# A change to a kernel

A Trainium2 kernel in raw Bass. Each change is traced through the code before it is run; then its result is given, and at the end why.

## The inputs

From the reference program:

~~~python
D_MODEL = 1024
BATCH = 1
SEQ = 1024
DEPTH = 2
DEC_BATCH = 8
DEC_SEQ = 4
PAST_LEN = 2048
PAGE_SIZE = 128
N_MIXERS = 4
GROUP_W = D_MODEL // N_MIXERS
HEAD_DIM = 64
N_HEADS = GROUP_W // HEAD_DIM
CONV_W = 3
DIL_PAIRS = ((128, 1), (512, 4), (2048, 16))
DIL_BLOCK = 128
MAX_WINDOW = 2048
DSA_TOPK = 256
DSA_QBLOCK = 128
IDX_HEADS = 4
IDX_DIM = 32
CHUNK = 128
GMLP_GROUPS = 4
ROPE_THETA = 500000.0
ROPE_FRAC = 4
D_FF = -(-8 * D_MODEL // (3 * 256)) * 256
EPS = 1e-6
SPLIT_SIZES = (GROUP_W,) * 9 + (IDX_HEADS * IDX_DIM, IDX_DIM, IDX_HEADS) + (GROUP_W,) * 2
PROJ_COLS = sum(SPLIT_SIZES)
ATTN_SCALE = HEAD_DIM ** -0.5
kernel_name = "hymba_conv_dilated_dsa_gmlp_step"
_drawn_inputs = setup_inputs
def setup_inputs(seed: int = 0) -> dict:
    key = jax.random.key(seed)
    ks = jax.random.split(key, 24)
    n_pages = PAST_LEN // PAGE_SIZE
    n_pool = (5 * DEC_BATCH * n_pages) // 4
    wb = min(MAX_WINDOW, PAST_LEN)
    def nrm(k, shape, s=1.0):
        return s * jax.random.normal(k, shape, jnp.float32)
    perm = jax.random.permutation(ks[8], n_pool)
    page_table = perm[:DEC_BATCH * n_pages].reshape(DEC_BATCH, n_pages).astype(jnp.int32)
    return {
        "x_prompt": nrm(ks[0], (BATCH, SEQ, D_MODEL)),
        "x_sample": nrm(ks[1], (DEC_BATCH, DEC_SEQ, D_MODEL)),
        "cache_conv_a": nrm(ks[2], (DEPTH, DEC_BATCH, CONV_W - 1, GROUP_W)),
        "cache_k_b": nrm(ks[3], (DEPTH, DEC_BATCH, wb, N_HEADS, HEAD_DIM)),
        "cache_v_b": nrm(ks[4], (DEPTH, DEC_BATCH, wb, N_HEADS, HEAD_DIM)),
        "cache_k_c": nrm(ks[5], (DEPTH, n_pool, PAGE_SIZE, N_HEADS, HEAD_DIM)),
        "cache_v_c": nrm(ks[6], (DEPTH, n_pool, PAGE_SIZE, N_HEADS, HEAD_DIM)),
        "cache_kidx_c": nrm(ks[7], (DEPTH, n_pool, PAGE_SIZE, IDX_DIM)),
        "page_table": page_table,
        "w_in": nrm(ks[9], (DEPTH, D_MODEL, PROJ_COLS), D_MODEL ** -0.5),
        "conv_w_a": nrm(ks[10], (DEPTH, CONV_W, GROUP_W), 0.5),
        "ln_g_d": 1.0 + nrm(ks[11], (DEPTH, GROUP_W), 0.05),
        "ln_b_d": nrm(ks[12], (DEPTH, GROUP_W), 0.02),
        "w_s_d": nrm(ks[13], (DEPTH, GMLP_GROUPS, CHUNK, CHUNK), CHUNK ** -0.5),
        "b_s_d": 1.0 + nrm(ks[14], (DEPTH, GMLP_GROUPS, CHUNK), 0.1),
        "w_o": nrm(ks[15], (DEPTH, D_MODEL, D_MODEL), D_MODEL ** -0.5),
        "w_gate": nrm(ks[16], (DEPTH, D_MODEL, D_FF), D_MODEL ** -0.5),
        "w_up": nrm(ks[17], (DEPTH, D_MODEL, D_FF), D_MODEL ** -0.5),
        "w_down": nrm(ks[18], (DEPTH, D_FF, D_MODEL), D_FF ** -0.5),
        "g_pre_mix": 1.0 + nrm(ks[19], (DEPTH, D_MODEL), 0.05),
        "g_post_mix": 1.0 + nrm(ks[20], (DEPTH, D_MODEL), 0.05),
        "g_pre_ffn": 1.0 + nrm(ks[21], (DEPTH, D_MODEL), 0.05),
        "g_post_ffn": 1.0 + nrm(ks[22], (DEPTH, D_MODEL), 0.05),
    }
def setup_inputs(seed=0):
    import zlib
    import numpy as np
    out = dict(_drawn_inputs(seed))
    spreads = {}
    factors = {'ln_b_d': 2.872}
    for name, (base, spread) in spreads.items():
        noise = np.random.default_rng([zlib.crc32(name.encode()), seed]).standard_normal(out[name].shape)
        drawn = base * np.exp(spread * noise) if base else spread * noise
        out[name] = __import__('jax').numpy.asarray(drawn.astype(out[name].dtype))
    for name, factor in factors.items():
        out[name] = (out[name] * factor).astype(out[name].dtype)
    return out
~~~

## The kernel

This version passes the check below. Parts that the changes do not touch are left out, as marked.

~~~python
from contextlib import ExitStack, contextmanager
import numpy as np
import concourse.bass as bass
from concourse import mybir
ALU = mybir.AluOpType
ACT = mybir.ActivationFunctionType
AX = mybir.AxisListType
F32 = mybir.dt.float32
BF16 = mybir.dt.bfloat16
I32 = mybir.dt.int32
F32R = mybir.dt.float32r
P = 128
D = 1024
DEPTH = 2
SEQ = 1024
DB, DT = 8, 4
# ... lines 17 to 20 left out
GW = 256
NH, HD = 4, 64
IXH, IXD = 4, 32
TOPK = 256
FF = 2816
EPS = 1e-6
SCALE = HD ** -0.5
THETA = 500000.0
NEG = -1e30
SLOTS = [7, 6, 3, 2, "s", 5, 4]
N_COUNTED = 4
MASKED = ["s", 7, 6, 5, 4, 3, 2]
KC = D // P
FC = FF // P
NS = DB * DT
TILES = SEQ // P + 1
PT = SEQ // P
T = SEQ + NS
TH = T // 3
# ... lines 40 to 49 left out
CT = PAGES
# ... lines 51 to 53 left out
PAGES_AT = 170720
# ... lines 55 to 61 left out
def cols(n):
    return slice(n * P, n * P + tok(n))
# ... lines 64 to 68 left out
def constants():
# ... lines 70 to 78 left out
    hb, hh, ht = row // 32 + 4 * (row // 16 % 2), row // DT % NH, row % DT
# ... lines 80 to 82 left out
    key = np.concatenate([far, near])
# ... lines 84 to 120 left out
def program(nc, io):
    nc.disable_value_cache = True
    with ExitStack() as es:
# ... lines 124 to 132 left out
        def phase():
            with ExitStack() as st:
                c.phase_sems = []
                c.layer_sem = lambda name: c.phase_sems.append(st.enter_context(nc.semaphore(name + c.tag))) or c.phase_sems[-1]
# ... lines 137 to 143 left out
        c.ps = es.enter_context(nc.psum_tensor("ps", [P, NBANK, 512], F32))
# ... lines 145 to 153 left out
        c.act_hi = sb("act_hi", [P, KC, T], F32R)
        c.hT = nc.alloc_sbuf_tensor_at("hT", [P, KC, T], F32, offset=c.act_at)
        c.m_at = nc.sbuf_base
        c.mT = sb("mT", [P, KC, T])
# ... lines 158 to 172 left out
def load_x(c, st):
    nc, io, ps, xT, hT = c.nc, c.io, c.ps, c.xT, c.hT
    PIECES = ((0, 3), (3, 6), (6, TILES))
    at = lambda p_: slice(PIECES[p_][0] * P, min(PIECES[p_][1] * P, T))
# ... lines 177 to 190 left out
    with nc.Block() as block:
        @block.sync
        def _(sp):
# ... lines 194 to 205 left out
            for p_, (_, end) in enumerate(PIECES):
                sp.wait_ge(kept_1, end)
                sp.wait_ge(kept_2, end)
                sp.dma_start(c.xpark.rearrange("p (k t) -> p k t", k=KC)[:, :, at(p_)], xT[:, :, at(p_)]).then_inc(c.x_parked if p_ < 2 else c.x_last_parked, 16)
# ... lines 210 to 219 left out
        def _(pe):
            def turn(*tiles):
# ... lines 222 to 249 left out
        def _(act):
            def keep_first(n):
                act.wait_ge(turned, 2 * n + 1)
                act.activation(xT[:, 0:4, cols(n)], ps[:, 2 * n % NB_TURN, :].rearrange("p (k t) -> p k t", k=4)[:, :, 0:tok(n)],
                               ACT.Copy).then_inc(kept_1, 1)
            def keep(*tiles):
                for n in tiles:
                    act.wait_ge(turned, 2 * n + 2)
                    act.activation(xT[:, 4:8, cols(n)], ps[:, (2 * n + 1) % NB_TURN, :].rearrange("p (k t) -> p k t", k=4)[:, :, 0:tok(n)],
                                   ACT.Copy).then_inc(kept_2, 1)
            def square(p_):
                act.wait_ge(kept_1, PIECES[p_][1])
                act.wait_ge(kept_2, PIECES[p_][1])
                for k in range(KC):
                    if KC * p_ + k >= W_SQ:
                        act.wait_ge(summed, KC * p_ + k - W_SQ + 1)
                    act.activation(sq[:, k % W_SQ, 0:wide(p_)], xT[:, k, at(p_)], ACT.Square).then_inc(squared, 1)
            def root(p_):
                act.wait_ge(summed, KC * p_ + KC)
                act.activation(rstd[:, p_ % 2, 0:wide(p_)], ps[:, 6, 0:wide(p_)], ACT.Sqrt, bias=c.eps[:, 0:1], scale=1.0 / D).then_inc(rooted, 1)
# ... lines 270 to 282 left out
        def _(dve):
            def keep(*tiles):
                for n in tiles:
                    dve.wait_ge(turned, 2 * n + 1)
                    dve.tensor_copy(xT[:, 0:4, cols(n)], ps[:, 2 * n % NB_TURN, :].rearrange("p (k t) -> p k t", k=4)[:, :, 0:tok(n)]).then_inc(kept_1, 1)
# ... lines 288 to 313 left out
    c.kT = {"b": c.xT[:, 0:2, :], "c": c.xT[:, 2:4, :]}
# ... lines 315 to 318 left out
    c.chunk = {"b": 2, "c": 4}
# ... lines 320 to 327 left out
def early_buffers(c, sem):
    at = [PAGES_AT]
    def place(name, shape):
        t = c.nc.alloc_sbuf_tensor_at(name, shape, F32, offset=at[0])
        at[0] += 4 * int(np.prod(shape[1:]))
        return t
    c.ki_in = place("ki_in", [P, PAST // 512, DB, P])
    c.W = place("w_in_slots", [P, 2, KC, GW])
    c.causal, c.new_ok = place("causal", [P, P]), place("new_ok", [NS, NS])
    c.rep_heads, c.sum_heads = place("rep_heads", [NS, P]), place("sum_heads", [P, NS])
    c.bounds = place("count_bounds", [P, 4, len(SLOTS)])
    assert at[0] == EARLY_END
    c.w_in = [sem(f"w_in{i}") for i in range(2)]
    c.ki_sem, c.const_in = [sem(f"ki_in{ch}") for ch in range(PAST // 512)], sem("ix_const_in")
    c.x_parked, c.x_last_parked = sem("x_parked"), sem("x_last_parked")
    c.early_sems = [*c.w_in, *c.ki_sem, c.const_in, c.x_parked, c.x_last_parked]
# ... lines 344 to 349 stand in the diff
    for a, w in BLOCKS[g]:
        sp.dma_start(c.W[:, g % 2, :, o:o + w], w_all[:, :, a:a + w]).then_inc(c.w_in[g % 2], 16)
        o += w
# ... lines 353 to 356 left out
def load_output_rows(c, sp, k):
    sp.dma_start(c.wo_raw[:, k, :], c.io["w_o"][c.l][k * P:(k + 1) * P, :]).then_inc(c.wo_in[k], 16)
# ... lines 359 to 366 left out
def mix_in(c, st):
    nc, io, ps, hT, l = c.nc, c.io, c.ps, c.hT, c.l
# ... lines 369 to 378 left out
    score = {n: sb(f"score_{n}", [P, (n + 1) * P])[:, :] for n in range(TOPK // P, PT)}
# ... lines 380 to 411 left out
    at = {x: slice(j, j + 1) for j, x in enumerate(SLOTS)}
# ... lines 413 to 476 left out
    before = [max((j for j in range(i) if bank[j] == bank[i]), default=None) for i in range(NU)]
# ... lines 478 to 490 left out
    with nc.Block() as block:
        @block.sync
        def _(sp):
# ... lines 494 to 498 left out
            for i, (g, n, _) in enumerate(units):
# ... lines 500 to 514 left out
                if i == SPREAD_AT:
                    sp.wait_ge(q["ki_turned"], HC)
                    sp.dma_start(ln_g, io["ln_g_d"][l].rearrange("(o n) -> o n", o=1).to_broadcast([P, GW])).then_inc(late_in, 16)
                    sp.dma_start(ln_b, io["ln_b_d"][l].rearrange("(o n) -> o n", o=1).to_broadcast([P, GW])).then_inc(late_in, 16)
# ... lines 519 to 528 left out
                if i == first[BV]:
                    sp.wait_ge(ln_done, TILES)
                    sp.dma_start(io["s_v_d"][l].rearrange("b t n -> (b t) n"), c.vn[:NS, PT, :]).then_inc(v_out, 16)
# ... lines 532 to 542 left out
        def _(pe):
            def project(i):
# ... lines 545 to 551 left out
                if g in ROWS:
# ... lines 553 to 557 left out
                    if n == PT:
                        pe.wait_ge(in_, NCONST)
                        pe.wait_ge(part_kept, ROWS.index(g) + 1)
# ... lines 561 to 569 left out
            def turn(r):
# ... lines 571 to 591 left out
            def turn_queries():
# ... lines 593 to 596 left out
                pe.matmul(ps[:, 3, P:P + IXH], rep_heads[:, :], c.wi[:NS, PT, :], start=True, stop=True).then_inc(q["ixq_turned"], 1)
# ... lines 598 to 625 left out
            def new_heads():
                pe.wait_ge(q["s_relu"], HC)
                pe.matmul(ps[:, 4, 0:NS], ixf[0:32, :], c.kiT[0:32, SEQ:T], start=True, stop=True).then_inc(q["s_heads"], 1)
# ... lines 629 to 642 left out
            def gate(x):
# ... lines 644 to 648 left out
                tiles = range(2 * x, min(2 * x + 2, TILES))
                for k in range(2):
                    if tiles[0] < PT:
                        out, bias = ps[:, 3, k * 2 * P:(k + 1) * 2 * P], b_pair[:, k, :, :].rearrange("p n t -> p (n t)")
                    else:
                        out = ps[:, 3, k * 2 * P:k * 2 * P + NS].rearrange("p (b t) -> p b t", b=DB)
                        bias = b_pair[:, k, 0, 0:DT].unsqueeze(1).to_broadcast([2, DB, DT])
# ... lines 656 to 701 left out
        def _(act):
            def unload(i):
                g, n, th = units[i]
                act.wait_ge(proj_done, i + 1)
                if g in ROWS:
                    m = tok(n)
                    if n == parts_at(g):
                        w = sum(x for _, x in blocks[g])
                        act.activation(part[:, 0:w], ps[:, bank[i], GW:GW + w], ACT.Copy).then_inc(part_kept, 1)
# ... lines 711 to 722 left out
                    act.activation(dst, src[:, 0:w], ACT.Copy).then_inc(freed_act, 1)
# ... lines 724 to 736 left out
            def root_left():
                act.wait_ge(left_sum, 1)
                act.activation(rstd_x, ps[:, 7, 0:wide], ACT.Sqrt, bias=c.eps[:, 0:1], scale=1.0 / D).then_inc(left_root, 1)
# ... lines 740 to 748 left out
            def copy_pages(ch):
# ... lines 750 to 752 left out
                act.activation(ki_t[:, :, :].rearrange("p (r e) t -> p r (e t)", r=4), ps[:, 4:8, 0:2 * P], ACT.Copy).then_inc(q["ki_copied"], 1)
            def count_step(j):
                act.wait_ge(q["cand"], j + 1)
                for x in by_act:
                    act.activation(junk[x], score[x], ACT.Sign, bias=cand[:rows[x], at[x]].bitcast(F32),
                                   accum_out=count[:rows[x], at[x]]).then_inc(q["counted"], 1)
            def unturn(r):
# ... lines 760 to 763 left out
                act.activation(dst, ps[:, turn_bank[r], 0:2 * P].rearrange("p (q t) -> p q t", q=2)[:, :, 0:m], ACT.Copy).then_inc(tp_freed, 1)
            def keep_gate(x):
                act.wait_ge(gated, x + 1)
                m = 2 * P if 2 * x + 1 < TILES else NS
                act.activation(c.mT[:, 6:8, 2 * x * P:2 * x * P + m], ps[:, 3, :].rearrange("p (k t) -> p k t", k=2)[:, :, 0:m],
                               ACT.Copy).then_inc(gate_kept, 1)
            def background(kind, j):
                if kind == "step":
                    count_step(j)
                elif kind == "end":
                    act.wait_ge(q["ended"], 1)
                    for x in MASKED:
                        act.activation(score[x], score[x], ACT.Copy, scale=sign[:rows[x], at[x]]).then_inc(q["unsigned"], 1)
                elif j:
                    make_mask(j - 1)
            def make_mask(j):
                x = MASKED[j]
                act.wait_ge(q["united"], j + 1)
                if x == "s":
                    act.activation(junk[x][:, 0:PAST].rearrange("p (h t n) -> p h t n", h=HC, t=4),
                                   score[x][:, 0:PAST].rearrange("p (h n t) -> p h t n", h=HC, t=4), ACT.Copy, bias=NEG, scale=-NEG)
                    act.activation(junk[x][:, PAST:], score[x][:, PAST:], ACT.Copy, bias=NEG, scale=-NEG).then_inc(q["mask"], 1)
                    return
                act.activation(junk[x], score[x], ACT.Copy, bias=NEG, scale=-NEG).then_inc(q["mask"], 1)
            done = 0
            for i in range(NU):
# ... lines 790 to 802 left out
                if i == LN_AT:
                    act.wait_ge(mv_done, TILES)
                    act.activation(ln_r[:, :], mv[:, :, 1], ACT.Sqrt, bias=c.eps[:, 0:1]).then_inc(ln_rooted, 1)
# ... lines 806 to 815 left out
        def _(pool):
# ... lines 817 to 821 left out
            for n in range(TILES):
                m = tok(n)
                pool.tensor_scalar(c.vn[:m, n, :], c.vn[:m, n, :], mv[:m, n, 0:1], ln_r[:m, n:n + 1],
                                   ALU.subtract, ALU.mult).then_inc(ln_1, 1)
# ... lines 826 to 833 left out
            for j, x in enumerate(MASKED):
                pool.wait_ge(q["sel"], j + 1)
                pool.tensor_tensor(score[x], score[x], junk[x], ALU.add).then_inc(q["united"], 1)
# ... lines 837 to 840 left out
        def _(dve):
# ... lines 842 to 876 left out
            def unload(r):
# ... lines 878 to 885 left out
                dve.tensor_copy(c.kiT[:, cols(n)], ps[:, 2, P:P + m]).then_inc(tp_freed, 1)
# ... lines 887 to 926 left out
            def sample_keep(ch):
# ... lines 928 to 930 left out
                else:
                    dve.tensor_copy(score["s"][:, ch * 512:(ch + 1) * 512], ps[:NS, 3, :]).then_inc(q["s_kept"], 1)
# ... lines 933 to 956 left out
            def search_step(j):
                k = BITS - 1 - j
                for x in by_dve:
                    steps[0] += 1
                    reach(x, cand[:, at[x]].bitcast(F32), count[:, at[x]]).then_inc(q["step"], 1)
# ... lines 962 to 987 left out
            def choose(j):
# ... lines 989 to 995 left out
                dve.scalar_tensor_tensor(out=X, in0=X, scalar=rank_max[:m, at[x]], in1=same, op0=ALU.is_le, op1=ALU.mult).then_inc(q["sel"], 1)
# ... lines 997 to 1027 left out
            def keep_state():
                dve.wait_ge(state_turned, 1)
                dve.tensor_copy(state_t, ps[:NST, 3, 0:GW]).then_inc(state_copied, 1)
            def multiply(i):
# ... lines 1032 to 1034 left out
                if g in (AB, DU):
# ... lines 1036 to 1038 left out
                    dve.tensor_tensor(x, x, ps[:, bank[i], 0:TH], ALU.mult).then_inc(freed_dve, 1)
# ... lines 1040 to 1128 left out
def attend(c, st):
    nc, io, ps, l = c.nc, c.io, c.ps, c.l
# ... lines 1131 to 1142 left out
    half_head, row_tok = sb("half_head", [P, 2, GW]), sb("row_tok", [P, NS])
    own_half = sb("own_half", [P, 2, GW])
    bias_b = sb("bias_b", [P, SEQ])
    S = sb("scores", [P, 2, 2, SEQ])
# ... lines 1147 to 1149 left out
    in_, scored, biased, maxed, exped, turned, unloaded, rep_done, valued, inv_kept, out_done = (
        s(f"at_{n}") for n in ("in", "scored", "biased", "maxed", "exped", "turned", "unloaded", "rep", "valued", "inv_kept", "out"))
    order = "cb"
    jobs = [(x, n, p) for x in order for n in reversed(range(PT)) for p in range(2)]
    J = len(jobs)
    pieces = [(j, a, min(512, (n + 1) * P - a)) for j, (x, n, p) in enumerate(jobs) for a in range(0, (n + 1) * P, 512)]
    pieces_of = [[i for i, (jj, _, _) in enumerate(pieces) if jj == j] for j in range(J)]
# ... lines 1157 to 1162 stand in the diff
    SS = {x: of_h(tiles[x] * P + NS) for x in "bc"}
    kt = of_h(2, QB, 2, 2 * P)
    kt_flat = flat[:, used[0] - 2 * QB * 4 * P:used[0]]
    PSs = {"c": kt_flat[:, 0:(CT + 1) * P].rearrange("p (n t) -> p n t", t=P),
           "b": kt_flat[:, (CT + 1) * P:(CT + BT + 2) * P].rearrange("p (n t) -> p n t", t=P)}
    smx, ssm, srs = ({x: sb(f"{n}_{x}", [P, 1]) for x in "bc"} for n in ("max_s", "sum_s", "inv_s"))
# ... lines 1169 to 1174 left out
    kitems = [(x, ci, a, nt, b) for x in order for ci, (a, nt) in enumerate(chunks[x]) for b in range(DB)]
    NK = len(kitems)
    items = [("k", *it) for it in kitems] + [("v", *it) for it in kitems]
    NQ = NK // QB
    NQ_C = len(chunks["c"]) * DB // QB
    names = ("const", "zero", "rep_16", "qf", "qz", "turned", "copied_act", "copied_dve", "qk", "spilt", "max", "exp", "inv", "p_turned", "p_act", "p_dve",
             "pv", "owned", "gathered", "out")
# ... lines 1182 to 1187 stand in the diff
    def loads_of(i):
        _, x, ci, a, nt, b = items[i]
        dst = slots[i % NSLOT].rearrange("p (t n) -> p t n", t=4)
# ... lines 1191 to 1196 left out
        before = [j for j in range(i % NSLOT, i + 1, NSLOT)]
# ... lines 1198 to 1201 left out
    def wait_slot(eng, i):
        if i >= NSLOT:
# ... lines 1204 to 1206 left out
            else:
                eng.wait_ge(q["pv"], (j - NK) // QB + 1)
    def scores_done(Q, hf):
        return 2 * Q + hf + 1 + (Q >= NQ_C)
    ALL_SCORES = 2 * NQ + 2
    def half(i, hf):
        nt = kitems[i][3]
        return 2 * hf, min(2, nt - 2 * hf)
    pgroups = [(x, a, min(4, tiles[x] - a)) for x in order for a in range(0, tiles[x], 4)]
# ... lines 1216 to 1222 stand in the diff
        sample.append((at, (kind, *arg)))
    halves = [(Q, hf, j) for Q in range(NQ) for hf in range(2) for j in range(0, QB, 2)]
    waiting = []
    for i, (Q, hf, j) in enumerate(halves):
# ... lines 1227 to 1233 stand in the diff
        if j == QB - 2:
            x, ci, _, _, b = kitems[QB * Q]
            todo = [("quad", Q, hf)]
            if b and hf:
                todo.append(("spill", x, ci))
            waiting.append((i, todo))
# ... lines 1240 to 1248 stand in the diff
        then("vgroup", g, dt=LOAD)
    for g in range(NPC, len(pgroups)):
        then("probs", g, dt=0.3)
    for g in range(2, NQ):
        then("vgroup", g, dt=LOAD * QB)
        if g == NQ_C:
            sample[-1:-1] = [(at, ("own", "c"))]
# ... lines 1256 to 1262 stand in the diff
        prompt.append((at * STRETCH, (kind, *arg)))
        at += cost
    for j in range(J + 2):
        for e, i in enumerate(pieces_of[j] if j < J else ()):
            if e == 1 and j >= 2:
                step("values", j - 2, cost=0.45 + 0.215 * (jobs[j - 2][1] + 1))
            step("score", i, cost=0.35 + 0.0017 * pieces[i][2])
        if j >= 2 and (j >= J or len(pieces_of[j]) == 1):
            step("values", j - 2, cost=0.45 + 0.215 * (jobs[j - 2][1] + 1))
        if 1 <= j <= J:
# ... lines 1273 to 1275 left out
        if 1 <= j <= J:
            mine = batches_of[j - 1]
            for e in range(0, len(mine), 2):
                step("turn", *mine[e:e + 2], cost=0.11 * sum(batches[b][3] for b in mine[e:e + 2]))
# ... lines 1280 to 1285 stand in the diff
            for dst, name in ((rep_rows[:, :], "rep_rows"), (bias_sb[:, :], "bias_sb"),
                              (half_head[:, :, :].rearrange("p u n -> p (u n)"), "half_head"), (row_tok[:, :], "row_tok")):
                sp.dma_start(dst, io[name]).then_inc(q["const"], 16)
# ... lines 1289 to 1298 left out
        def _(pool):
            for i in range(2 * NK):
                which, x, ci, _, _, b = items[i]
                if x == "c":
                    e = b * len(chunks["c"]) + ci
                    wait_slot(pool, i)
                    pool.indirect_dma_start(slots[i % NSLOT], None, pages[which],
# ... lines 1306 to 1311 stand in the diff
        def _(pe):
# ... lines 1313 to 1329 stand in the diff
            def values(j):
                x, n, p = jobs[j]
                pe.wait_ge(unloaded, batches_of[j][-1] + 1)
                if j:
                    pe.wait_ge(out_done, j)
                for t in range(n + 1):
                    for hh in range(2):
                        h = 2 * p + hh
                        pe.matmul(ps[64 * hh:64 * hh + 64, O_BANK, 0:P], c.v[x][:, t, h * HD:(h + 1) * HD], PTs[:, hh, t, :],
# ... lines 1339 to 1354 left out
            def quad(Q, hf):
# ... lines 1356 to 1359 left out
                if u == 0 and hf == 0:
                    pe.wait_ge(q["qz"], 2 * order.index(x) + 2)
# ... lines 1362 to 1381 left out
            def turn_probs(g):
                x, a, nt = pgroups[g]
                pe.wait_ge(q["exp"], order.index(x) + 1)
# ... lines 1385 to 1398 left out
                pe.wait_ge(q["p_dve"], n // 2)
            def value_group(g):
                x, ci, a, nt, b0 = kitems[QB * g]
# ... lines 1402 to 1420 stand in the diff
                xi = order.index(x)
                pe.wait_ge(q["const"], 64)
                pe.wait_ge(q["owned"], 2 * xi + 2)
# ... lines 1424 to 1430 stand in the diff
                if kind == "score":
                    score(*arg)
                elif kind == "turn":
                    for b in arg:
                        turn(b)
                elif kind == "values":
                    values(*arg)
                elif kind == "keys":
# ... lines 1439 to 1461 left out
        def _(act):
            def exps(j):
# ... lines 1464 to 1467 left out
                for hh in range(2):
                    row = S[:, j % 2, hh, 0:(n + 1) * P]
                    act.activation(row, row, ACT.Exp, bias=nmx[:, j % 2, hh:hh + 1], accum_out=sm[:, j % 2, hh:hh + 1]).then_inc(exped, 1)
            def unload(b):
                j, hh, a, nb = batches[b]
# ... lines 1473 to 1475 left out
                act.activation(PTs[:, hh, a:a + nb, :].rearrange("p b t -> p (b t)"), ps[:, 2 + b % 2, 0:nb * P], ACT.Copy).then_inc(unloaded, 1)
            def copy_keys(i, hf):
                Q, idx, dst, src = keys_of(i, hf)
                act.wait_ge(q["turned"], idx + 1)
# ... lines 1480 to 1485 stand in the diff
            def copy_probs(g):
                if g % 2:
# ... lines 1488 to 1492 left out
                act.activation(dst, src, ACT.Copy).then_inc(q["p_act"], 1)
            def keep_inverse(j):
# ... lines 1495 to 1497 left out
                act.activation(inv_cols[:, j % 2, :], ps[:, O_BANK, P:2 * P], ACT.Copy).then_inc(inv_kept, 1)
            for kind, *arg in events:
                if kind == "exp":
                    exps(*arg)
                elif kind == "out":
                    keep_inverse(*arg)
                elif kind == "turn":
                    for b in arg:
# ... lines 1506 to 1513 stand in the diff
        def _(dve):
            spills = [0]
            def bias_scores(i):
                j, a, w = pieces[i]
                x, n, p = jobs[j]
                N = (n + 1) * P
# ... lines 1520 to 1523 left out
                    dve.wait_ge(turned, batches_of[j - 2][-1] + 1)
                bias = bias_b[:, SEQ - N + a:SEQ - N + a + w] if x == "b" else c.mask_c[:, mask_at(n)][:, a:a + w]
# ... lines 1526 to 1532 stand in the diff
                    dve.wait_ge(biased, 2 * i + 2)
                    dve.tensor_scalar(nmx[:, j % 2, :], mx[:, j % 2, 1 if a else 0, :], -1.0, None, ALU.mult).then_inc(maxed, 1)
# ... lines 1535 to 1539 left out
            def out(j):
                x, n, p = jobs[j]
                dve.wait_ge(inv_kept, j + 1)
                dve.tensor_tensor(c.mT[:, c.chunk[x] + p, cols(n)], ps[:, O_BANK, 0:P], inv_cols[:, j % 2, :], ALU.mult).then_inc(out_done, 1)
# ... lines 1544 to 1549 left out
            def spill(x, ci):
# ... lines 1551 to 1553 left out
                if x == "c":
                    dve.tensor_scalar(SS[x][:, a * P:(a + nt) * P], ps[:, S_BANK, 0:nt * P], SCALE, None, ALU.mult).then_inc(q["spilt"], 1)
# ... lines 1556 to 1558 left out
            def soft(x):
                xi, N = order.index(x), tiles[x] * P
                dve.wait_ge(q["qk"], ALL_SCORES if x == "b" else scores_done(NQ_C - 1, 1) + 1)
                spills[0] += 1
                if x == "c":
                    dve.tensor_scalar(SS[x][:, N:], ps[:, S_BANK, 0:NS], SCALE, None, ALU.mult).then_inc(q["spilt"], 1)
# ... lines 1565 to 1577 left out
            def own_rows(x):
                xi = order.index(x)
                dve.wait_ge(q["exp"], xi + 1)
                dve.reciprocal(srs[x][:, :], ssm[x][:, :]).then_inc(q["inv"], 1)
                dve.wait_ge(q["inv"], xi + 1)
                dve.wait_ge(q["pv"], NQ_C if x == "c" else NQ)
# ... lines 1584 to 1596 stand in the diff
                dve.memset(qz[x], 0.0).then_inc(q["zero"], 1)
                dve.wait_ge(q["zero"], 2 * xi + 2)
                for hp in range(2):
                    for hl in range(2):
                        h = 2 * hp + hl
                        rows = slice(64 * hl, 64 * hl + 64)
                        for u in range(2):
                            a = SEQ + u * QB * DT
                            ins = dve.tensor_copy(qf[x][rows, hp, :].rearrange("p (j r) -> p j r", j=QB)[:, :, 16 * u + 4 * h:16 * u + 4 * h + DT],
                                                  c.mT[rows, c.chunk[x] + hp, a:a + QB * DT].rearrange("p (j t) -> p j t", j=QB))
                ins.then_inc(q["qf"], 1)
                dve.wait_ge(q["qf"], 1 + xi)
# ... lines 1609 to 1646 left out
def channel(c, st):
    nc, io, ps, l, xT, mT, hT = c.nc, c.io, c.ps, c.l, c.xT, c.mT, c.hT
    xpark = c.xpark.rearrange("p (k t) -> p k t", k=KC)
    of = lambda th: slice(th * TH, (th + 1) * TH)
    final = l == DEPTH - 1
    third = lambda a, th: a[:, :, of(th)]
    bank = lambda b: ps[:, b, 0:TH]
    def place(name, at, shape, dt=F32):
        assert at + 4 * int(np.prod(shape[1:])) <= SBUF_END
        return nc.alloc_sbuf_tensor_at(name + c.tag, shape, dt, offset=at)
# ... lines 1657 to 1663 stand in the diff
    sq, acc, rstd = place("mix_sq", at_scr + 8 * TH, [P, 2, TH]), place("mix_acc", at_scr + 16 * TH, [P, TH]), place("mix_rstd", at_scr + 20 * TH, [P, TH])
    gains = c.gains
    assert at_scr + 24 * TH <= GAINS_AT
    def y(th, k):
        return y_odd[:, k, :] if th == 1 else y_even[:, k, :] if k < 6 else y_even2[:, k - 6, :]
    at_slot = [c.m_at + 8192 * s_ for s_ in range(3)] + [rest + 8192 * s_ for s_ in range(3)] + [PAGES_AT]
    w_hi = [place(f"w_hi{s_}", a, [P, KC, P], F32R) for s_, a in enumerate(at_slot)]
    w_raw = [place(f"w_raw{s_}", a + 4096, [P, KC, P]) for s_, a in enumerate(at_slot)]
    w_lo = [place(f"w_lo{s_}", a + 4096, [P, KC, P], F32R) for s_, a in enumerate(at_slot)]
# ... lines 1673 to 1714 left out
    kind = lambda n: blocks[seq[n][0]][0]
    nth = [sum(kind(x) == kind(n) for x in range(n + 1)) for n in range(len(seq))]
    chunk = lambda p_, i: parts[p_][i]
# ... lines 1718 to 1722 left out
    wo_in = c.wo_in
    c.phase_sems.extend(wo_in)
    g_in, parked = s("g_in"), s("parked")
    wo_hi_done, wo_lo_done, m_hi, m_lo, m_mm, m_sq, y_kept, m_add, m_sum, m_root, m_inv, scaled, x_done, x_sq, x_add, h_raw, h_hi, h_lo = (
# ... lines 1727 to 1735 left out
    with nc.Block() as block:
# ... lines 1737 to 1783 left out
        def _(pe):
# ... lines 1785 to 1790 left out
            def mix(d, k, th):
                return terms(d, wo_hi[:, k, d * P:(d + 1) * P], wo_lo[:, k, d * P:(d + 1) * P], act_hi[:, k, of(th)], act_lo[:, k, of(th)], k == 0, k == KC - 1)
            def mix_sum_1(th):
                pe.wait_ge(m_add, (KC - 1) * (th + 1))
                pe.wait_ge(y_kept, KC * (th + 1))
                add_up(acc[:, :], 7, m_sum)
            def mix_sum_2(th):
# ... lines 1798 to 1817 stand in the diff
                    if k == KC - 1:
                        ins.then_inc(m_mm, 1)
            for th in (1, 2):
# ... lines 1821 to 1836 left out
            for n, (j, th) in enumerate(seq):
# ... lines 1838 to 1850 left out
                for k in range(K):
                    if j == 0:
                        pe.wait_ge(h_lo, KC * th + k + 1)
                    if what == "down" and i == 0:
                        pe.wait_ge(a_lo_done, up_nth[chunk(p_, k), th])
# ... lines 1856 to 1950 left out
        def _(act):
            def split_m(th, k):
                act.activation(act_hi[:, k, of(th)], mT[:, k, of(th)], ACT.Copy).then_inc(m_hi, 1)
            def keep(th, d):
# ... lines 1955 to 1964 left out
                act.activation(y(th, d), bank(d), ACT.Copy).then_inc(y_kept, 1)
            def root(r):
# ... lines 1967 to 1969 left out
                act.activation(rstd[:, :], bank(7), ACT.Sqrt, bias=c.eps[:, 0:1], scale=1.0 / D).then_inc(m_root, 1)
# ... lines 1971 to 1974 left out
            def split_h(th, *ks):
                for k in ks:
                    act.wait_ge(h_raw, KC * th + k + 1)
                    act.activation(act_hi[:, k, of(th)], y(th, k), ACT.Copy).then_inc(h_hi, 1)
            def split_w(j):
# ... lines 1980 to 1990 stand in the diff
            for th in (1, 2):
                for k in range(KC):
                    split_m(th, k)
# ... lines 1994 to 2061 left out
            def root_y(th):
# ... lines 2063 to 2066 left out
                act.activation(rstd1[:, :], bank(6), ACT.Sqrt, bias=c.eps[:, 0:1], scale=1.0 / D).then_inc(d_root, 1)
            def root_x(th):
# ... lines 2069 to 2071 left out
                act.activation(rstd2[:, :], bank(7), ACT.Sqrt, bias=c.eps[:, 0:1], scale=1.0 / D).then_inc(x2_root, 1)
# ... lines 2073 to 2076 left out
            def keep_y(*halves):
                for i in halves:
# ... lines 2079 to 2082 left out
                    act.activation(yt[:m, i % NYT, :], ps[:m, y_bank(i), :], ACT.Copy).then_inc(y_kept_act, 1)
# ... lines 2084 to 2118 left out
        def _(pool):
# ... lines 2120 to 2129 left out
                        pool.wait_ge(x_add, (KC - 1) * th + k - 1)
                    pool.tensor_tensor(y(th, 0), y(th, 0), y(th, k), ALU.add).then_inc(x_add, 1)
            def rest_of_w(j):
# ... lines 2133 to 2143 stand in the diff
            add_x(0, 1, 2)
            add_y(1, 3)
            add_x(0, 3, 4, 5)
# ... lines 2147 to 2178 left out
            add_y2(0, *range(1, KC))
            add_y2(1, *range(1, KC))
        @block.vector
# ... lines 2182 to 2188 stand in the diff
                dve.reciprocal(rstd[:, :], rstd[:, :]).then_inc(m_inv, 1)
                dve.wait_ge(m_inv, r)
            dve.wait_ge(g_in, 64)
            for th in range(3):
# ... lines 2193 to 2202 left out
                for k in range(KC + 1):
# ... lines 2204 to 2206 left out
                    if k:
                        dve.wait_ge(h_hi, KC * th + k)
                        dve.tensor_tensor(act_lo[:, k - 1, of(th)], y(th, k - 1), act_hi[:, k - 1, of(th)].bitcast(F32), ALU.subtract).then_inc(h_lo, 1)
            ups = 0
            for n, (j, th) in enumerate(seq):
# ... lines 2212 to 2215 left out
                if what == "up":
# ... lines 2217 to 2220 left out
                    dve.tensor_tensor(raw, bank(unit_bank(n)), sg(chunk(p_, i), th), ALU.mult).then_inc(mul, 1)
# ... lines 2222 to 2225 left out
                    dve.tensor_tensor(a_lo[i][:, of(th)], raw, a_hi[i][:, of(th)].bitcast(F32), ALU.subtract).then_inc(a_lo_done, 1)
# ... lines 2227 to 2310 left out
def build(nc, shapes):
    io = {n: nc.dram_tensor(f"in_{n}", sh, dt, kind="ExternalInput").ap() for n, (sh, dt) in shapes.items()}
    for n, sh in _OUTS:
        io[n] = nc.dram_tensor(f"out_{n}", sh, F32, kind="ExternalOutput").ap()
# ... lines 2315 to 2324 left out
~~~

## The check

Each version is built for the chip and then run in the instruction-level simulator with its race detector on. The run must end, and the outputs must be finite and agree with the reference within bounds. A version can fail by a data race, a semaphore race, a deadlock, NaN or inf, wrong values, a read of memory that it has not written, or a refusal by the build. The simulator fills memory that was never written with NaN and refuses most reads of bytes that still belong to an earlier tile.

## Change 1, to the kernel above

~~~diff
--- before.py
+++ after.py
@@ -344,6 +344,8 @@
     c.gains = c.nc.alloc_sbuf_tensor_at("gains", [P, 4, KC], F32, offset=GAINS_AT)
     c.rstd_y, c.rstd_x = (c.nc.alloc_sbuf_tensor_at(n, [P, TH], F32, offset=c.m_at + 24576 + 4 * TH * i) for n, i in (("rstd_y", 3), ("rstd_x", 4)))
     c.wo_raw = c.nc.alloc_sbuf_tensor_at("wo_raw", [P, KC, D], F32, offset=c.m_at + 8 * KC * T + 4 * KC * D)
+    c.wo_hi = c.nc.alloc_sbuf_tensor_at("wo_hi", [P, KC, D], F32R, offset=c.m_at + 8 * KC * T)
+    c.wo_lo = c.nc.alloc_sbuf_tensor_at("wo_lo", [P, KC, D], F32R, offset=c.m_at + 8 * KC * T + 4 * KC * D)
     c.wo_in = [sem(f"wo_in{k}") for k in range(KC)]
 def load_columns(c, sp, g, l):
     w_all, o = c.io["w_in"][l].rearrange("(k p) n -> p k n", p=P), 0
@@ -1157,6 +1159,10 @@
     batches = [(j, hh, a, min(4, n + 1 - a)) for j, (x, n, p) in enumerate(jobs) for hh in range(2) for a in range(0, n + 1, 4)]
     batches_of = [[i for i, b in enumerate(batches) if b[0] == j] for j in range(J)]
     O_BANK, K_BANK, S_BANK = 4, 5, 7
+    s_bank = lambda i: 2 if i in (1, 3) else 0
+    s_before = lambda i: max((x for x in range(i) if s_bank(x) == s_bank(i)), default=None)
+    NFIRST = 4
+    V_BANK, G_BANK = {"c": S_BANK, "b": K_BANK + 1}, {"c": K_BANK, "b": S_BANK}
     tiles = {"b": BT, "c": CT}
     QB = 4
     qz = {x: of_h(2, DB, 32) for x in "bc"}
@@ -1182,6 +1188,7 @@
     q = {n: s(f"sm_{n}") for n in names}
     by_pool = [s(f"sm_pages_in{i}") for i in range(NSLOT)]
     by_sp = [s(f"sm_window_in{i}") for i in range(NSLOT)]
+    wo_split = s("wo_split")
     scol = slice(SEQ, T)
     pages = {n: io[f"cache_{n}_c"].rearrange("l g (j c) h d -> (l g j) (c h d)", c=4) for n in "kv"}
     win = {n: io[f"cache_{n}_b"][l].rearrange("b s h d -> b s (h d)") for n in "kv"}
@@ -1216,7 +1223,7 @@
     pgroups = [g for g in pgroups if g[0] == "c"] + [("c", CT, 0)] + [g for g in pgroups if g[0] == "b"] + [("b", BT, 0)]
     NPC = sum(g[0] == "c" for g in pgroups)
     LOAD, STRETCH = 2.3, 1.9
-    sample, at = [(5.0, ("ask", "c")), (50.0, ("ask", "b"))], 3.0
+    sample, at = [(7.0, ("ask", "c")), (50.0, ("ask", "b"))], 5.0
     def then(kind, *arg, dt=0.0):
         nonlocal at
         at += dt
@@ -1227,7 +1234,7 @@
         then("keys", QB * Q + j, hf, dt=LOAD)
         if i == 5:
             then("const")
-        if waiting and waiting[0][0] + 1 <= i:
+        while waiting and waiting[0][0] + 1 <= i:
             _, todo = waiting.pop(0)
             for event in todo:
                 then(*event)
@@ -1240,9 +1247,11 @@
             if b and hf and ci == len(chunks[x]) - 1:
                 waiting.append((i + 1, [("new", x)]))
                 waiting.append((i + 2, [("soft", x)]))
+                waiting.append((i + 4, [("softexp", x)]))
+        waiting.sort(key=lambda w: w[0])
     for _, todo in waiting:
         for event in todo:
-            then(*event)
+            then(*event, dt=1.5)
     for g in range(NPC):
         then("probs", g, dt=0.3)
     for g in range(2 * QB // QB):
@@ -1256,7 +1265,7 @@
         if g == NQ_C + 1:
             then("gather", "c")
     then("own", "b")
-    then("gather", "b")
+    then("gather", "b", dt=3)
     prompt, at = [], 0.0
     def step(kind, *arg, cost=0.0):
         nonlocal at
@@ -1280,6 +1289,8 @@
         if j < J:
             step("exp", j)
     events = [e for _, e in sorted(sample + prompt, key=lambda te: te[0])]
+    events.insert(events.index(("exp", J - 1)), ("split",))
+    assert events.index(("score", NFIRST - 1)) < min(i for i, e in enumerate(events) if e[0] == "turn")
     with nc.Block() as block:
         @block.sync
         def _(sp):
@@ -1306,6 +1317,9 @@
                                             bass.IndirectOffsetOnAxis(ap=c.page_rows[:, e:e + 1], axis=0)).then_inc(by_pool[i % NSLOT], 16)
             for i in range(NSLOT):
                 pool.wait_ge(by_pool[i], 16 * sum(items[j][1] == "c" for j in range(i, 2 * NK, NSLOT)))
+            for k in range(2):
+                pool.wait_ge(wo_split, k + 1)
+                pool.tensor_tensor(c.wo_lo[:, k, :], c.wo_raw[:, k, :], c.wo_hi[:, k, :].bitcast(F32), ALU.subtract)
             assert [x.num for x in by_pool] == list(range(by_pool[0].num, by_pool[0].num + NSLOT))
             pool.dma_reset(range(by_pool[0].num, by_pool[0].num + NSLOT))
         @block.tensor
@@ -1313,17 +1327,19 @@
             def score(i):
                 j, a, w = pieces[i]
                 x, n, p = jobs[j]
-                if i:
-                    pe.wait_ge(biased, 2 * i)
+                if s_before(i) is not None:
+                    pe.wait_ge(biased, 2 * s_before(i) + 2)
                 for hh in range(2):
                     r = slice(64 * hh, 64 * hh + 64)
-                    ins = pe.matmul(ps[:, hh, 0:w], c.mT[r, c.chunk[x] + p, cols(n)], c.kT[x][r, p, a:a + w], start=True, stop=True)
+                    ins = pe.matmul(ps[:, s_bank(i) + hh, 0:w], c.mT[r, c.chunk[x] + p, cols(n)], c.kT[x][r, p, a:a + w], start=True, stop=True)
                 ins.then_inc(scored, 1)
             def turn(b):
                 j, hh, a, nb = batches[b]
                 pe.wait_ge(exped, 2 * j + hh + 1)
                 if b >= 2:
                     pe.wait_ge(unloaded, b - 1)
+                else:
+                    pe.wait_ge(biased, 2 * NFIRST)
                 for t in range(nb):
                     ins = pe.transpose(ps[:, 2 + b % 2, t * P:(t + 1) * P], S[:, j % 2, hh, (a + t) * P:(a + t + 1) * P], c.ident[:, :])
                 ins.then_inc(turned, 1)
@@ -1402,19 +1418,17 @@
                 u = b0 // QB
                 if g in (0, NQ_C):
                     wait_probs(NPC if x == "c" else len(pgroups))
-                    if x == "b":
-                        pe.wait_ge(q["owned"], 2)
-                    else:
+                    if x == "c":
                         pe.wait_ge(q["spilt"], len(chunks["b"]) + len(chunks["c"]) + 2)
                     for h in range(2):
-                        pe.matmul(ps[:, S_BANK, h * GW:(h + 1) * GW], PSs[x][:NS, tiles[x], :], c.v[x][:NS, PT, :],
+                        pe.matmul(ps[:, V_BANK[x], h * GW:(h + 1) * GW], PSs[x][:NS, tiles[x], :], c.v[x][:NS, PT, :],
                                   start=(h == 0), stop=False, skip_group_check=True)
                 for j in range(QB):
                     wait_loaded(pe, NK + QB * g + j)
                 for t in range(nt):
                     for j in range(QB):
                         src = slots[(NK + QB * g + j) % NSLOT].rearrange("p (t n) -> p t n", t=4)
-                        ins = pe.matmul(ps[32 * j:32 * j + 32, S_BANK, u * GW:(u + 1) * GW], PSs[x][:, a + t, 32 * j:32 * j + 32],
+                        ins = pe.matmul(ps[32 * j:32 * j + 32, V_BANK[x], u * GW:(u + 1) * GW], PSs[x][:, a + t, 32 * j:32 * j + 32],
                                         src[:, t, :], start=False, stop=(ci == len(chunks[x]) - 1 and t == nt - 1), skip_group_check=True)
                 ins.then_inc(q["pv"], 1)
             def gather(x):
@@ -1424,7 +1438,7 @@
                 wait_probs(len(pgroups))
                 for hp in range(2):
                     for h in range(2):
-                        ins = pe.matmul(ps[:, K_BANK + xi, hp * NS:(hp + 1) * NS], own_half[:, h, hp * P:(hp + 1) * P], row_tok[:, :],
+                        ins = pe.matmul(ps[:, G_BANK[x], hp * NS:(hp + 1) * NS], own_half[:, h, hp * P:(hp + 1) * P], row_tok[:, :],
                                         start=(h == 0), stop=(h == 1))
                 ins.then_inc(q["gathered"], 1)
             for kind, *arg in events:
@@ -1480,6 +1494,12 @@
                 if Q:
                     act.wait_ge(q["qk"], scores_done(Q - 1, hf))
                 act.activation(dst, src, ACT.Copy).then_inc(q["copied_act"], 1)
+            def split():
+                act.wait_ge(q["pv"], NQ)
+                for k in range(2):
+                    act.wait_ge(c.wo_in[k], 16)
+                    act.activation(c.wo_hi[:, k, :], c.wo_raw[:, k, :], ACT.Copy).then_inc(wo_split, 1)
+                    act.activation(c.act_hi[:, k, 0:TH], c.mT[:, k, 0:TH], ACT.Copy)
             def soft(x):
                 act.wait_ge(q["max"], order.index(x) + 1)
                 act.activation(SS[x], SS[x], ACT.Exp, bias=smx[x][:, 0:1], accum_out=ssm[x][:, 0:1]).then_inc(q["exp"], 1)
@@ -1506,8 +1526,10 @@
                         unload(b)
                 elif kind == "keys":
                     copy_keys(*arg)
-                elif kind == "soft":
+                elif kind == "softexp":
                     soft(*arg)
+                elif kind == "split":
+                    split()
                 elif kind == "probs":
                     copy_probs(*arg)
         @block.vector
@@ -1526,7 +1548,7 @@
                 if a:
                     dve.wait_ge(biased, 2 * i)
                 for hh in range(2):
-                    dve.tensor_tensor_reduce(out=S[:, j % 2, hh, a:a + w], in0=ps[:, hh, 0:w], in1=bias, scale=SCALE,
+                    dve.tensor_tensor_reduce(out=S[:, j % 2, hh, a:a + w], in0=ps[:, s_bank(i) + hh, 0:w], in1=bias, scale=SCALE,
                                              scalar=mx[:, j % 2, 0, hh:hh + 1] if a else NEG, op0=ALU.add, op1=ALU.max,
                                              accum_out=mx[:, j % 2, 1 if a else 0, hh:hh + 1]).then_inc(biased, 1)
                 if a + w == N:
@@ -1584,13 +1606,13 @@
                 if xi:
                     dve.wait_ge(q["gathered"], xi)
                 for h in range(2):
-                    dve.scalar_tensor_tensor(out=own_half[:, h, :], in0=ps[:, S_BANK, h * GW:(h + 1) * GW], scalar=srs[x][:, 0:1],
+                    dve.scalar_tensor_tensor(out=own_half[:, h, :], in0=ps[:, V_BANK[x], h * GW:(h + 1) * GW], scalar=srs[x][:, 0:1],
                                              in1=half_head[:, h, :], op0=ALU.mult, op1=ALU.mult).then_inc(q["owned"], 1)
             def copy_out(x):
                 xi = order.index(x)
                 dve.wait_ge(q["gathered"], xi + 1)
                 dve.tensor_copy(c.mT[:, c.chunk[x]:c.chunk[x] + 2, scol],
-                                ps[:, K_BANK + xi, 0:2 * NS].rearrange("p (k t) -> p k t", k=2)).then_inc(q["out"], 1)
+                                ps[:, G_BANK[x], 0:2 * NS].rearrange("p (k t) -> p k t", k=2)).then_inc(q["out"], 1)
             def place_queries(x):
                 xi = order.index(x)
                 dve.memset(qf[x][:, :, :], 0.0).then_inc(q["zero"], 1)
@@ -1657,7 +1679,7 @@
     rest = c.m_at + 4 * KC * T
     act_hi, act_lo = c.act_hi, place("act_lo", rest, [P, KC, T], F32R)
     over = rest + 4 * KC * T
-    wo_hi, wo_raw, wo_lo = place("wo_hi", over, [P, KC, D], F32R), c.wo_raw, place("wo_lo", over + 4 * KC * D, [P, KC, D], F32R)
+    wo_hi, wo_raw, wo_lo = c.wo_hi, c.wo_raw, c.wo_lo
     at_scr = over + 8 * KC * D
     y_even, y_even2 = place("y_even", c.m_at + 24576, [P, 6, TH]), place("y_even2", at_scr, [P, 2, TH])
     y_odd = place("y_odd", c.m_at + 13312, [P, KC, TH])
@@ -1798,20 +1820,16 @@
                 pe.wait_ge(x_add, (KC - 1) * (th + 1))
                 pe.wait_ge(m_root, 2 * th + 1)
                 add_up(y(th, 0), 7, m_sum)
-            pe.wait_ge(m_hi, 1)
             for d in range(KC):
-                if d % 4 == 0:
-                    pe.wait_ge(wo_hi_done, d // 4 + 1)
                 pe.matmul(bank(d), wo_hi[:, 0, d * P:(d + 1) * P], act_hi[:, 0, of(0)], start=True, stop=False)
             pe.wait_ge(m_lo, 1)
             for d in range(KC):
                 pe.matmul(bank(d), wo_hi[:, 0, d * P:(d + 1) * P], act_lo[:, 0, of(0)], start=False, stop=False)
             for d in range(KC):
-                if d % 4 == 0:
-                    pe.wait_ge(wo_lo_done, d // 4 + 1)
                 pe.matmul(bank(d), wo_lo[:, 0, d * P:(d + 1) * P], act_hi[:, 0, of(0)], start=False, stop=False)
             for k in range(1, KC):
-                pe.wait_ge(wo_lo_done, k + 2)
+                if k >= 2:
+                    pe.wait_ge(wo_lo_done, k - 1)
                 pe.wait_ge(m_lo, k + 1)
                 for d in range(KC):
                     ins = mix(d, k, 0)
@@ -1980,11 +1998,7 @@
                 K = sources[j].shape[1]
                 act.wait_ge(w_in[slot(j)], 16 * (loads_before(j) + 1))
                 act.activation(w_hi[slot(j)][:, 0:K, :], w_raw[slot(j)][:, 0:K, :], ACT.Copy).then_inc(w_hi_done, 1)
-            act.wait_ge(wo_in[0], 16)
-            act.activation(wo_hi[:, 0, 0:512], wo_raw[:, 0, 0:512], ACT.Copy).then_inc(wo_hi_done, 1)
-            split_m(0, 0)
-            act.activation(wo_hi[:, 0, 512:1024], wo_raw[:, 0, 512:1024], ACT.Copy).then_inc(wo_hi_done, 1)
-            for k in range(1, KC):
+            for k in range(2, KC):
                 act.wait_ge(wo_in[k], 16)
                 act.activation(wo_hi[:, k, :], wo_raw[:, k, :], ACT.Copy).then_inc(wo_hi_done, 1)
                 split_m(0, k)
@@ -2133,11 +2147,8 @@
                 K = sources[j].shape[1]
                 pool.wait_ge(w_hi_done, j + 1)
                 pool.tensor_tensor(w_lo[slot(j)][:, 0:K, :], w_raw[slot(j)][:, 0:K, :], w_hi[slot(j)][:, 0:K, :].bitcast(F32), ALU.subtract).then_inc(w_lo_done, 1)
-            for a in (0, 512):
-                pool.wait_ge(wo_hi_done, a // 512 + 1)
-                pool.tensor_tensor(wo_lo[:, 0, a:a + 512], wo_raw[:, 0, a:a + 512], wo_hi[:, 0, a:a + 512].bitcast(F32), ALU.subtract).then_inc(wo_lo_done, 1)
-            for k in range(1, KC):
-                pool.wait_ge(wo_hi_done, k + 2)
+            for k in range(2, KC):
+                pool.wait_ge(wo_hi_done, k - 1)
                 pool.tensor_tensor(wo_lo[:, k, :], wo_raw[:, k, :], wo_hi[:, k, :].bitcast(F32), ALU.subtract).then_inc(wo_lo_done, 1)
             add_y(0, *range(1, KC))
             add_y(1, 1, 2)
@@ -2182,7 +2193,8 @@
         def _(dve):
             for th in range(3):
                 for k in range(KC):
-                    dve.wait_ge(m_hi, KC * th + k + 1)
+                    if th or k >= 2:
+                        dve.wait_ge(m_hi, KC * th + k - 1)
                     dve.tensor_tensor(act_lo[:, k, of(th)], mT[:, k, of(th)], act_hi[:, k, of(th)].bitcast(F32), ALU.subtract).then_inc(m_lo, 1)
             def invert(r):
                 dve.wait_ge(m_root, r)
~~~

### Trace

1. Hunks in order.
- `early_buffers`: `c.wo_hi` and `c.wo_lo` at `c.m_at + 8*KC*T` and that plus `4*KC*D`.
- `attend` setup: `s_bank`, `s_before`, `NFIRST`, `V_BANK`, `G_BANK`; semaphore `wo_split`.
- Schedule: start times, `if` to `while`, event `softexp`, a sort, dt values, event `split`, one assert.
- Pool: `wo_lo` rows 0 and 1.
- PE: `score` and `turn` waits, banks of value groups and gather, two waits dropped.
- ACT: `split()`, exp moved to `softexp`.
- DVE: bank indices only.
- `channel`: `wo_hi`/`wo_lo` taken from `c`; counts of `m_hi`, `wo_hi_done`, `wo_lo_done` shifted for rows 0 and 1.

2. Addresses. `over = rest + 4*KC*T = m_at + 8*KC*T`, so `c.wo_hi` is where the old `wo_hi` was. `c.wo_lo` equals `c.wo_raw` in address, as the old `wo_lo` at `over + 4*KC*D` did. With T=1056, `wo_hi` starts at m_at+67584 and `wo_raw` at m_at+100352. Shapes are [P,8,1024], F32R, `wo_hi` written by ACT and `wo_lo` by Pool as before. No space grows.

3. Score banks. Job 0 has n=7, N=1024, two pieces; job 1 is also n=7, so pieces 0 to 3 are jobs 0 and 1. Pieces 0 and 2 use banks 0/1, pieces 1 and 3 banks 2/3, pieces from 4 on banks 0/1. `biased` rises by 2 per piece.
- score(2): before is 0, waits 2.
- score(3): before is 1, waits 4.
- score(4): before is 2, waits 6.
- score(5): before is 4, waits 10.
Each wait covers the last DVE read of the same bank pair. Closed.

4. Do the transposes, also on banks 2/3, collide with pieces 1 and 3? `turn(0)` and `turn(1)` wait `biased >= 8`, which is all four pieces read. Later turns follow on the PE queue and wait `unloaded`. Can that wait hang? Job 1 (pieces 2 and 3) is scored before job 0 is turned, which the assert checks. `bias_scores` waits on `turned` only for `j - 2`, so not for jobs 0 and 1. It closes, given that DVE handles the score events in list order; that dispatch is left out.

5. Value and gather banks. `V_BANK`: c in 7, b in 6. `G_BANK`: c in 5, b in 7. Order is "cb".
- The first b value group no longer waits `owned >= 2`. It writes bank 6, while `own_rows("c")` reads bank 7. Different banks, so no collision by the PSUM page of the Trainium skill.
- Who used bank 6 before? Keys and probability transposes. `wait_probs(len(pgroups))` stays ahead of the first b matmul, and all `probs` events precede group NQ_C.
- `gather("c")` uses bank 5, also after `wait_probs`.
- `gather("b")` writes bank 7: it waits `owned >= 4`, so both c reads of bank 7 are complete.
- `copy_out` uses `G_BANK[x]` and `own_rows` uses `V_BANK[x]`, matching the writers. `own_half` reuse still waits `gathered`.
The b group opens with start=(h==0) over 128 partitions of bank 6, clearing its bits; h=1 then overwrites columns 256 to 511. Closed.

6. Event list. For the last c half i, `new` has key i+1, `soft` i+2, `softexp` i+4. The next quad, key i+2, is appended after `soft`, so the stable sort leaves `soft` first and both pop at i+3. The quad still comes after `soft`. Copying keys at i+3 waits a quad emitted at i+1. `softexp` pops at i+5; only `turn_probs` and `own_rows` wait on `q["exp"]`, both much later. For b the remainder emits quad, spill, new, soft, softexp in order. `ask c` at 7.0 precedes the first keys at 7.3. No cycle here.

7. Does `split` deadlock? ACT stops on `pv >= NQ` just before exp J-1, so for that wait it is enough that the last `vgroup` comes earlier in the list. BT is left out. The three dilations seen by four queries need about 512 + 1536/4 = 896 keys, 7 tiles, 2 chunks. Then NK = 32+16 = 48, NQ = 12, NQ_C = 8.
Sample time: 5 + 48*2.3 = 115.4; five leftovers at 1.5 give 122.9; probs 1.5; two groups 4.6; probs 0.9; ten groups at 9.2 reach about 222.
Prompt time: per p and x, the sum over n of 0.6526(n+1) + 0.45 + 0.35*pieces is 23.5+3.6+4.2 = 31.3; times 4 is 125; times 1.9 is 238, less about 3 after exp 31. That is 235, plus any cost of the unseen step lines.
222 is before 235, so value group 11 precedes `split`. The group's inputs (probabilities, page and window loads) come from earlier ACT and DVE events, Pool and SP. No cycle at that wait under this estimate; a larger BT would change it.

8. What bytes does `split` overwrite?
- `c.act_hi[:, 0:2, 0:TH]` shares `hT`. Its floats are 0–352 and 1056–1408. The `of_h` body is left out; if it carves `hT`, qz b occupies 0–512 and SS b lies from 1024. Quads and probability transposes read those before the last value group on PE, and matmuls complete in order per the TensorE page of the Trainium skill, so `pv = NQ` covers them.
- `c.mT[:, 0:2, 0:TH]` is read. The chunks written in `attend` are `c.chunk` 2 to 5, so rows 0 and 1 are untouched.
- `wo_hi` rows 0 and 1 are 8192 bytes at m_at+67584. The tenant in `attend` is in left-out allocations; the `pv` wait fits the value slots, and nothing printed contradicts it.
- `wo_raw` rows 0 and 1 need `wo_in[0..1]`, waited at 16. Where `load_output_rows` is called is left out.

9. Pool: `wo_lo` row k waits `wo_split >= k+1`, after ACT has read `wo_raw` row k and written `wo_hi` row k. The subtraction is in place, element on element, as the former in-place split was. All pool loads are issued before it, and ACT's wait on `pv` needs none of these instructions, so no cycle. Neither `wo_lo` nor the `act_hi` copy has an increment; the next reads are in another `nc.Block`, so ordering rests on the phase boundary, whose code is left out.

10. Channel counts.
- `wo_hi_done`: rows 2..7 give 1..6; Pool waits k-1. Agree.
- `wo_lo_done`: PE waits k-1 for k>=2: row 2 at 1, row 7 at 6. Agree.
- `m_hi`: th 0 gives 6, th 1 and 2 give 16, total 22. DVE waits 8*th+k-1: th 0 k=2 is 1, th 1 k=0 is 7, th 2 k=7 is 22. Agree.
- `m_lo` keeps all 24 increments, so PE's `m_lo >= k+1` holds. At k=1 it covers `act_lo`, with `wo_hi`, `wo_lo` and `act_hi` from `attend`.
- th 0 columns are 0:352, exactly what `split` wrote. Other readers of these counters may be in left-out lines.

11. Weighing. No printed wait is short and no bank is shared without a wait. The riskiest access is ACT writing `wo_hi` and `act_hi` while prompt attention still runs; `act.wait_ge(q["pv"], NQ)` closes it for buffers of the sample path. What remains is a hang if the estimated schedule is wrong, or a race at the unseen tenant of m_at+67584. The forecast is that it passes.

Verdict before the run: it passes the check (chance of passing: 77 in 100).

### Result

The version passed the check. It also gave the right result on a Trainium2 chip.

## Why change 1 passed

A near version deadlocked:

~~~text
DeadlockException: Deadlock detected!
simulate(): machine quiescent with 17 timeline(s) still parked — deadlock:
  Core 0: PE waits for ACT, ACT waits for PE.
  Core 0: PE is stuck at I-5433 (Matmult, kernel.py:1368): sm_copied_act_0 (Sem226) is 36 and must be >= 37. ACT I-6861 (Activation, kernel.py:1495) would add 1, but ACT is stuck at it; 11 more instructions would add to it.
  Core 0: ACT is stuck at I-6861 (Activation, kernel.py:1495): sm_qk_0 (Sem228) is 17 and must be >= 18. PE I-5454 (Matmult, kernel.py:1382) would add 1, but comes 18 instructions after I-5433, where PE is stuck; 8 more instructions would add to it.
[cut]
~~~

From that version to this one:

~~~diff
--- before.py
+++ after.py
@@ -1235,5 +1235,5 @@
         if i == 5:
             then("const")
-        if waiting and waiting[0][0] + 1 <= i:
+        while waiting and waiting[0][0] + 1 <= i:
             _, todo = waiting.pop(0)
             for event in todo:
@@ -1249,4 +1249,5 @@
                 waiting.append((i + 2, [("soft", x)]))
                 waiting.append((i + 4, [("softexp", x)]))
+        waiting.sort(key=lambda w: w[0])
     for _, todo in waiting:
         for event in todo:
~~~

The easiest break is the event order where the c keys end. The rule comes from the code: `copy_keys` waits `q["qk"] >= scores_done(Q - 1, hf)`, so a quad must enter the list early enough for PE to reach it. The last c half is i = 31. It queues new at 32, soft at 33, softexp at 35; half 33 then queues quad (8, 0) at 33.

In the near version the queue is first-in first-out with one pop per half. Softexp stands ahead, pops at 36, and quad (8, 0) follows at 37, after the keys of 37. The ACT copy of half 36 is the 37th and needs `scores_done(8, 0)` = 18. The message has ACT waiting for 18 at 17, and PE waiting for `copied_act` 37 at 36, with the needed matmul 18 instructions later. Likely PE is at the key transposes of half 37, whose lines are left out.

Here `waiting.sort(key=lambda w: w[0])` puts quad (8, 0) before softexp, and the `while` pops it with soft at 34, before half 36. By the code, either edit alone seems to break this cycle (not run).

The trace in hindsight. The forecast was right. Step 6 decided it: quad (8, 0) pops at i+3 = 34. It then tested the copy at i+3, not the one at i+5 = 36 that waits for this quad, where the near version stuck. One count in step 1 is false: PE does not drop two waits. In `attend` it drops one, `owned >= 2` before the first b value group, and in `channel` three wait lines go, on `m_hi`, `wo_hi_done` and `wo_lo_done`. Nothing later in the trace used that count. Step 7's guess NQ = 12 is borne out by the message: 36 + 1 + 11 = 48 ACT copies, 17 + 1 + 8 = 26 = ALL_SCORES. Steps 4, 7, 8 and 9 rested on left-out lines: DVE dispatch, BT, the tenant at `wo_hi`, the phase boundary. The pass settles those doubts for the simulator, and the chip gave the right result in its run.

To carry over. When an event is added to a deferred queue that orders several engines' instruction streams, replay the queue around the new entry and check that each event others wait on is emitted before the waiter blocks the engine that must supply it.
